# A change to a kernel

A Trainium2 kernel in raw Bass. Each change is traced through the code before it is run; then its result is given, and at the end why.

## The inputs

From the reference program:

~~~python
D_MODEL = 1024
BATCH = 1
SEQ = 256
DEPTH = 2
N_MIXERS = 4
Q_BLOCK = 128
GATHER_CHUNK = 16
MAX_POS_OFFSET = 4096
MLA_HEADS = 8
MLA_NOPE = 128
MLA_ROPE = 64
MLA_V = 128
MLA_Q_RANK = 256
MLA_KV_RANK = 256
ROPE_BASE = 10000.0
MOBA_HEADS = 8
MOBA_HD = 128
MOBA_BLOCK = 256
MOBA_TOPK = 3
NSA_HEADS = 8
NSA_GROUPS = 2
NSA_HD = 128
NSA_CMP_LEN = 32
NSA_CMP_STRIDE = 16
NSA_SEL_BLOCK = 64
NSA_SEL_TOPN = 16
NSA_WINDOW = 512
NSA_FORCE_BONUS = 100.0
SB_HEADS = 8
SB_HD = 128
D_FF = 2816
CONV_W = 3
LN_EPS = 1e-5
RMS_EPS = 1e-6
NEG = -1e30
TINY = 1e-30
DEEPNORM_ALPHA = (2 * DEPTH) ** 0.25
DEEPNORM_BETA = (8 * DEPTH) ** -0.25
HEAD_DIM = 64
A_Q_HEADS = 8
A_KV_HEADS = 2
A_GROUP = A_Q_HEADS // A_KV_HEADS
WINDOW = 128
BLOCK = 128
B_HEADS = 8
A_WIDTH = A_Q_HEADS * HEAD_DIM
A_KV_WIDTH = A_KV_HEADS * HEAD_DIM
B_WIDTH = B_HEADS * HEAD_DIM
ATTN_WIDTH = A_WIDTH + B_WIDTH
ATTN_IN = sum(ATTN_SPLITS)
REL_BUCKETS = 32
REL_MAX_EXACT = 16
REL_MAX_DIST = 128
LRU_BLOCKS = 8
def setup_inputs(seed=0):
    out = dict(first_inputs(seed))
    for name, value in second_inputs(seed + 1).items():
        if name != "x":
            out[name + "_2"] = value
    return out
def setup_inputs(seed=0):
    import zlib
    import numpy as np
    out = dict(_drawn_inputs(seed))
    spreads = {}
    factors = {'ffn_conv_b': 8.0,
     'mla_q_norm': 8.0,
     'mla_kv_norm': 8.0,
     'rel_bias_2': 8.0,
     'norm_g_2': 7.186,
     'ada_b_2': 3.603,
     'attn_sinks_2': 64.0,
     'attn_b_f_2': 4.105,
     'lru_conv_b_2': 6.17,
     'lru_w_a_2': 3.219,
     'lru_b_a_2': 64.0,
     'lru_b_x_2': 33.728}
    for name, (base, spread) in spreads.items():
        noise = np.random.default_rng([zlib.crc32(name.encode()), seed]).standard_normal(out[name].shape)
        drawn = base * np.exp(spread * noise) if base else spread * noise
        out[name] = __import__('jax').numpy.asarray(drawn.astype(out[name].dtype))
    for name, factor in factors.items():
        out[name] = (out[name] * factor).astype(out[name].dtype)
    return out
~~~

## The kernel

This version passes the check below. Parts that the changes do not touch are left out, as marked.

~~~python
from contextlib import ExitStack
import numpy as np
import concourse.bass as bass
from concourse import mybir
P = 128
D = 1024
KT = D // P
S = 256
QB = S // P
DFF = 2816
FT = DFF // P
FI = FT // 2
HEADS = 8
NOPE, ROPE, VD = 128, 64, 128
# ... lines 15 to 34 left out
RAW = 3
UNITS = 6
UL = 1024
AHEAD = UNITS - 1
# ... lines 39 to 89 left out
    def cols(key, src, n0, n=256, copies=1):
# ... lines 91 to 169 left out
def build(nc, w, consts, out):
    chunks = weight_stream(w)
    chunk_of = {key: n for n, (key, _, _) in enumerate(chunks)}
    row_tiles = [2 if key[0] in ("uq", "ukv", "ffo", "mla_o", "moba_o", "attn_o", "lru_o") else KT
                 for key, _, _ in chunks]
# ... lines 175 to 177 left out
    for n, (key, parts, _) in enumerate(chunks):
# ... lines 179 to 183 left out
    def unit0(*key):
        return 2 * chunk_of[key]
    landed, count = [], [0] * RAW
    for n, (key, parts, _) in enumerate(chunks):
# ... lines 188 to 192 left out
    for n, (_, _, parts) in enumerate(mods):
# ... lines 194 to 198 left out
    with ExitStack() as ctx:
# ... lines 200 to 202 left out
        def sem(name):
            if name not in sems:
                sems[name] = ctx.enter_context(nc.semaphore(name))
            return sems[name]
# ... lines 207 to 210 left out
        h_hi = sb("h_hi", [P, KT * S], F32R)
        h_lo = sb("h_lo", [P, KT * S], F32R)
        o_hi = sb("o_hi", [P, KT * S], F32R)
        o_lo = sb("o_lo", [P, KT * S], F32R)
# ... lines 215 to 217 left out
        qz = sb("qz", [P, KT * S])
        kk = sb("kk", [P, 12 * S])
        vv = sb("vv", [P, 2 * 12 * P])
        of = sb("of", [P, KT * S])
        bias = sb("bias", [P, 8 * S])
# ... lines 223 to 227 left out
        lncol = sb("lncol", [P, 12 * KT])
# ... lines 229 to 238 left out
        bank = [ctx.enter_context(nc.psum_tensor(f"bank{i}", [P, 512], F32)) for i in range(8)]
        def tiles(t, a, b):
            return t[:, a * S:b * S]
# ... lines 242 to 247 left out
        def const(at, n=1):
# ... lines 249 to 254 left out
        turns = bias[:, 4 * S:5 * S]
        pos_i = vv[:, 2048:2048 + S].bitcast(I32)
        alibi = [vv[:, (t * 12 + 8) * P:(t * 12 + 8) * P + CAUSAL] for t in range(2)]
        mask = const(C_MASK, CAUSAL)
        ident = const(C_ID, P)
# ... lines 260 to 266 stand in the diff
                           for g in range(1, NG)]
        mod_end = [1 + max(n for n, (h, _, _) in enumerate(mods) if h == g) for g in range(NG)]
# ... lines 269 to 311 left out
        def raw_unit(u):
            at = (u % 2) * unit_len[u - 1]
            return raw[:, u // 2 % RAW, at:at + unit_len[u]]
# ... lines 315 to 321 left out
        turn_of = {key: n for n, key in enumerate(turn_keys)}
# ... lines 323 to 330 stand in the diff
        }
        gate_raw = [None, tiles(qz, 0, 2), tiles(qz, 2, 4), tiles(kk, 0, 2)]
        row_units = {"mla_o": 5, "moba_o": 4, "attn_o": 2, "lru_o": 0}
# ... lines 334 to 345 left out
        def _(sp):
            def weights(n, halves=range(2)):
                key, parts, width = chunks[n]
                if key[0] in paired:
                    for i in halves:
                        src = parts[i][0]
                        dst = raw_unit(2 * n + i).rearrange("p (k c) -> p k c", c=src.shape[2])
                        sp.dma_start(dst, src).then_inc(sem(f"w_in{n % RAW}_{i}"), 16)
                    return
                dst = raw[:, n % RAW, 0:length[n]].rearrange("p (k c) -> p k c", c=width)
                rows = row_tiles[n] // 2
                for i, (src, at) in enumerate(parts):
                    if key[0] == "uq":
                        to = dst[:, i // 2, at:at + 4 * src.shape[3]].rearrange("p (h c) -> p h c", h=4)
                        sp.dma_start(to, src[:, 0]).then_inc(sem(f"w_in{n % RAW}_{i // 2}"), 16)
                    else:
                        for j in halves:
                            sp.dma_start(dst[:, j * rows:(j + 1) * rows, at:at + src.shape[2]],
                                         src[:, j * rows:(j + 1) * rows]).then_inc(sem(f"w_in{n % RAW}_{j}"), 16)
            def first_modulation(k):
                sp.dma_start(row_halves(first_slot(k)), first_half[k]).then_inc(sem(f"first_in{k}"), 16)
            for i, name in enumerate(("c", "c_2")):
# ... lines 368 to 391 stand in the diff
            for i in range(2):
# ... lines 393 to 399 stand in the diff
                    sp.wait_ge(sem("out_rows"), 2 * t + h + 1)
                    sp.dma_start(out[0, t * P:(t + 1) * P, 512 * h:512 * h + 512], qrows(t, h)).then_inc(
                        sem("stored"), 16)
            sp.wait_ge(sem("stored"), 64)
        N_PARAM = sum(len(rows) for rows in PB) - 2
        @block.gpsimd
        def _(pool):
# ... lines 407 to 414 left out
            for k in (1, 3, 5, 7):
                if k == 3:
                    pool.dma_start(x[:, :].rearrange("p (t f) -> p t f", t=2),
                                   w["x"][0].rearrange("(t p) f -> p t f", p=P)).then_inc(sem("x_in"), 16)
# ... lines 419 to 426 stand in the diff
            pool.dma_start(ebias, probT[0:8, 0:CAUSAL].rearrange("h (q j) -> h q j", q=1).broadcast_to(
# ... lines 428 to 430 left out
            def alibi_table(h):
                if h >= 2:
# ... lines 433 to 438 stand in the diff
            for h in range(2, HEADS - 1):
# ... lines 440 to 445 left out
            pool.memset(vv[:, :], 0.0).then_inc(sem("vv_zero"), 1)
# ... lines 447 to 449 left out
            for a in range(0, P, SKEW):
                src = bass.AP(ebias.tensor, P - 1 - a, [[CAUSAL - 1, SKEW], [SKEW * CAUSAL, 8], [1, S]])
                pool.dma_start(grid(bias[a:a + SKEW, :], 8), src).then_inc(sem("bias_in"), 16)
# ... lines 453 to 455 left out
            for i in range(2):
                pool.wait_ge(sem("rg_read"), 8 * i + 8)
                pool.wait_ge(sem("xc_ready"), 2 * i + 2)
                pool.tensor_tensor(tiles(vv, 4 * i, 4 * i + 4), tiles(vv, 4 * i, 4 * i + 4),
                                   tiles(kk, 4 * i, 4 * i + 4), ALU.mult).then_inc(sem("ix_ready"), 1)
        @block.tensor
# ... lines 462 to 469 stand in the diff
                return pe.matmul(dst, cut(lo(u)), a_hi, start=False, stop=last, skip_group_check=True)
            def token_product(dst, u, cut, a_hi, a_lo, first, last):
                pe.matmul(dst, a_hi, cut(hi(u)), start=first, stop=False, skip_group_check=True)
                pe.matmul(dst, a_hi, cut(lo(u)), start=False, stop=False, skip_group_check=True)
                return pe.matmul(dst, a_lo, cut(hi(u)), start=False, stop=last, skip_group_check=True)
            def columns_unit(key, i, dst, a, width=256, e=None):
                u = unit0(*key) + i
                step = min(width, P)
                start_unit(u)
# ... lines 479 to 485 stand in the diff
                                              tiles(a[0], kt, kt + 1), tiles(a[1], kt, kt + 1), kt == 0 and f == 0,
                                              kt == KT - 1)
                ins.then_inc(sem("w_used"), 1)
# ... lines 489 to 491 left out
            def token_unit(key, i, dst):
                u = unit0(*key) + i
                start_unit(u)
                for k in range(4):
                    kt = 4 * i + k
# ... lines 497 to 500 left out
                ins.then_inc(sem("w_used"), 1)
# ... lines 502 to 514 left out
            def fold(g, b, parts=range(4)):
                pe.wait_ge(sem("mod_summed"), mod_end[g])
                for part in parts[:mod_width[g] // (4 * P)]:
# ... lines 518 to 527 left out
                    ins.then_inc(sem("fold_turned"), 1)
                    fold_n[0] += 1
            def keep_busy(count):
                for _ in range(count):
                    pe.matmul(bank[0][:, 0:S], o_hi[:, 0:P], tiles(h_hi, 0, 1), start=True, stop=True,
                              skip_group_check=True)
            def norm_turns(n):
                src = x if norm_src[n] == "x" else qz
                i, p = turn_index[n], norm_projection[n]
                pe.wait_ge(sem("fold_summed"), fold_n[0])
# ... lines 538 to 565 left out
            def score(kind, scores, h):
# ... lines 567 to 571 left out
                for i, (q, k) in enumerate(ops):
                    pe.matmul(b[:, 0:P], q[:, 0:P], k[:, 0:P], start=i == 0, stop=i == len(ops) - 1,
                              skip_group_check=True)
                for i, (q, k) in enumerate(ops):
                    ins = pe.matmul(b[:, P:CAUSAL], q[:, P:S], k[:, 0:S], start=False, stop=i == len(ops) - 1,
                                    skip_group_check=True)
                ins.then_inc(sem("scores"), 1)
            def attention(kind, scores, value, pair, beside):
                h0 = HEAD[kind]
                for t in range(HEADS + 2):
# ... lines 582 to 593 left out
                    if t >= 2:
# ... lines 595 to 603 left out
                        pe.matmul(dst, value(h, 0), pt[:, 0:S], start=not (pair and h % 2), stop=False,
                                  skip_group_check=True)
                        ins = pe.matmul(dst[:, P:S], value(h, 1), pt[:, S:CAUSAL], start=False, stop=True,
                                        skip_group_check=True)
# ... lines 608 to 624 left out
                ins.then_inc(sem("w_used"), 1)
# ... lines 626 to 638 left out
                            ins.then_inc(sem("w_used"), 1)
                    ins.then_inc(sem("w_used" if (t, h) == BLOCKS[-1] else "acc_done"), 1)
# ... lines 641 to 668 left out
                                    ins.then_inc(sem("w_used"), 1)
# ... lines 670 to 678 left out
                            row_block(u0, (o_hi, o_lo), slot(u0), 1, 1, False, False).then_inc(sem("w_used"), 1)
                            row_block(u0 + 1, (o_hi, o_lo), slot(u0 + 1), 1, 1, False, True).then_inc(sem("w_used"), 1)
# ... lines 681 to 696 left out
            pe.wait_ge(sem("first_summed"), KT)
            for j in range(2):
                for i in range(4):
                    at = (8 * j + i) * P
                    ins = pe.transpose(bank[2 + j][:, i * P:(i + 1) * P], modsum[:, at:at + P], ident)
# ... lines 702 to 716 stand in the diff
                if j:
# ... lines 718 to 744 left out
            for i, at in enumerate((C_DUP, C_DUPS)):
# ... lines 746 to 768 stand in the diff
                pe.wait_ge(sem("c_rooted"), 2)
# ... lines 770 to 775 left out
            key_bank = [[bank[0], bank[1]], [bank[4], bank[5]]]
# ... lines 777 to 802 stand in the diff
                if h == 0:
# ... lines 804 to 915 left out
            def gates(i):
                for j in range(2):
# ... lines 918 to 926 left out
                    ins.then_inc(sem("w_used"), 1)
# ... lines 928 to 940 left out
            columns_chunk(("l_gate", 2), bank[l_gate_banks[2]], (h_hi, h_lo))
            columns_chunk(("l_gate", 3), bank[l_gate_banks[3]], (h_hi, h_lo))
            pe.wait_ge(sem("rg_read"), 16)
            pe.wait_ge(sem("turn_read"), turn_of[("l_gate", 1)] + 1)
# ... lines 945 to 956 stand in the diff
            def product(*key):
# ... lines 958 to 967 stand in the diff
                act.dma_start(gain_row[n], w["ln_g"][n // 2, n % 2:n % 2 + 1, :].broadcast_to([P, D])).then_inc(
# ... lines 969 to 971 left out
            def sqrt_table():
                act.activation(nst(0, N_DUMMY), ones[:, 0:1], ACT.Sqrt)
# ... lines 974 to 998 left out
            def evict(n):
# ... lines 1000 to 1005 left out
                for m in range(KT):
                    if m % 2 == 0:
                        act.wait_ge(sem("xn_turned"), 4 * i + m // 2 + 1)
                    act.activation(tiles(hf, m, m + 1), h_slot(m), ACT.Identity,
                                   bias=lncol[:, 16 * e + 8 + m:16 * e + 9 + m],
                                   scale=lncol[:, 16 * e + m:16 * e + m + 1]).then_inc(sem("h_evicted"), 1)
# ... lines 1012 to 1059 left out
            def attention(kind, pair, first, beside=lambda t: None):
                h0 = HEAD[kind]
                sc = SCALE[kind]
                units = beside_units[kind]
                for t in range(-1, HEADS + 2):
                    first(t)
                    if 1 <= t <= HEADS:
# ... lines 1067 to 1072 left out
                        act.activation(head_cols(probT, g % 2), bank[2][:, 0:CAUSAL], ACT.Copy).then_inc(
                            sem("probT_ready"), 1)
                    if t + 1 < HEADS:
# ... lines 1076 to 1079 left out
                        act.activation(p[:, 0:P], p[:, 0:P], ACT.Exp, bias=st[:, 2:3], scale=sc,
                                       accum_out=st[:, 4:5]).then_inc(sem("exped"), 1)
                        act.activation(p[:, P:CAUSAL], p[:, P:CAUSAL], ACT.Exp, bias=st[:, 3:4], scale=sc,
                                       accum_out=st[:, 5:6]).then_inc(sem("exped"), 1)
# ... lines 1084 to 1091 stand in the diff
                        if not pair:
                            act.wait_ge(sem("head_out"), h0 + h + 1)
                            act.activation(tiles(o_hi, h, h + 1), bank[3][:, 0:S], ACT.Copy).then_inc(
                                sem("o_hi_ready"), 1)
                        elif h % 2:
                            act.wait_ge(sem("head_out"), h0 + h + 1)
                            n = h // 2 + (4 if kind == "fgt" else 0)
                            act.activation(tiles(of, n, n + 1), bank[3][:, 0:S], ACT.Copy).then_inc(
                                sem("pair_read"), 1)
                    if t + 1 < HEADS:
# ... lines 1102 to 1105 left out
                        act.activation(p[:, 0:P], p[:, 0:P], ACT.Copy, scale=st[:, 6:7]).then_inc(
# ... lines 1107 to 1112 stand in the diff
                    n = l * FI + i
# ... lines 1114 to 1117 left out
                    for t in range(2):
                        f = 2 * i + t
                        s = 2 * (n % 2) + t
                        act.activation(tiles(conv, s, s + 1), bank[0][:, t * S:(t + 1) * S], ACT.Identity,
                                       bias=cb[:, f:f + 1], scale=w2[:, 2 * FT + f:2 * FT + f + 1]).then_inc(
# ... lines 1123 to 1160 left out
            for m in range(4):
                act.wait_ge(sem("x_turned"), 2 * m + 2)
                act.activation(tiles(qz, 2 * m, 2 * m + 2), bank[4 + m][:, :], ACT.Copy).then_inc(sem("x_copied"), 1)
            act.wait_ge(sem("params_turned"), 1)
            for b, rows in enumerate(PB):
# ... lines 1166 to 1183 stand in the diff
            def rank_squares(j):
                act.wait_ge(sem("w_used"), (4, 6)[j])
                act.activation(tiles(kk, 2 * j, 2 * j + 2), bank[j][:, :], ACT.Square).then_inc(sem("c_squared"), 1)
            def rank_root(j):
# ... lines 1188 to 1208 stand in the diff
            def ukv_out(j):
                for i, b in enumerate(((0, 1), (4, 5))[j]):
                    act.activation(tiles(kk, 4 * j + 2 * i, 4 * j + 2 * i + 2), bank[b][:, :], ACT.Copy).then_inc(
                        sem("ukv_copied"), 1)
                for t, b in enumerate(((2, 4), (6, 7))[j]):
# ... lines 1214 to 1227 stand in the diff
                    act.wait_ge(sem("w_used"), unit0("ukv", 1) + 2)
                    ukv_out(1)
            attention("mla", False, mla_first)
# ... lines 1231 to 1241 left out
            def moba_out(i):
# ... lines 1243 to 1250 left out
                act.activation(dst, src, ACT.Copy).then_inc(sem("turn_read"), 1)
            for i in range(9):
                product("moba_in", i)
# ... lines 1254 to 1260 stand in the diff
                    act.wait_ge(sem("w_used"), unit0("moba_in", 9) + t)
# ... lines 1262 to 1273 left out
            act.activation(prob[0:16, 0:S], b[0:16, 0:S], ACT.Identity, bias=bf[:, :]).then_inc(sem("turn_read"), 1)
            act.wait_ge(sem("f_abs"), 1)
            act.activation(prob[0:16, 2 * S:3 * S], prob[0:16, S:2 * S], ACT.Exp, scale=-1.0).then_inc(
                sem("f_exp"), 1)
            b = turned(("a_kv", 0))
            act.activation(tiles(kk, 8, 10), b[:, :], ACT.Copy).then_inc(sem("turn_read"), 1)
# ... lines 1280 to 1305 left out
                    act.wait_ge(sem("w_used"), unit0("b_q", 0) + t)
# ... lines 1307 to 1324 left out
                    act.wait_ge(sem("w_used"), unit0("a_gate", 1) + t)
# ... lines 1326 to 1341 left out
            def first_taps(m):
                b = turned(("xr", m))
                for t in range(2):
                    f = 2 * m + t
                    act.activation(tiles(kk, f, f + 1), b[:, t * S:(t + 1) * S], ACT.Identity,
# ... lines 1347 to 1353 stand in the diff
                act.wait_ge(sem("xc_full"), 2 * m + 2)
                act.activation(tiles(o_hi, 2 * m, 2 * m + 2), tiles(kk, 2 * m, 2 * m + 2), ACT.Copy).then_inc(
                    sem("xc_hi"), 1)
            def decay(i):
                a, b = 4 * i, 4 * i + 4
                act.wait_ge(sem("rate_ready"), 4 * i + 4)
                act.activation(tiles(bias, a, b), tiles(qz, a, b), ACT.Tanh).then_inc(sem("rate_tanh"), 1)
                act.wait_ge(sem("rate_tanh"), i + 1)
                act.activation(tiles(of, a, b), tiles(qz, a, b), ACT.Exp, scale=2.0).then_inc(sem("decay_exp"), 1)
                act.wait_ge(sem("decay_exp"), 2 * i + 1)
                act.activation(tiles(qz, a, b), tiles(qz, a, b), ACT.Exp).then_inc(sem("decay_exp"), 1)
            def gates_out(i):
                product("wax", i)
                for j, (dst, pb) in enumerate(((qz, "b_a"), (vv, "b_x"))):
                    for k in range(4):
                        n = 4 * i + k
                        act.activation(tiles(dst, n, n + 1),
                                       bank[gate_banks[i][j][k // 2]][:, (k % 2) * S:(k % 2 + 1) * S], ACT.Sigmoid,
                                       bias=pcol[pb][:, n:n + 1]).then_inc(sem("rg_read"), 1)
            def input_root(i):
                act.wait_ge(sem("ratio_ready"), i + 1)
                act.activation(tiles(of, 4 * i, 4 * i + 4), tiles(of, 4 * i, 4 * i + 4), ACT.Sqrt,
                               scale=-1.0).then_inc(sem("input_root"), 1)
# ... lines 1377 to 1411 left out
            sqrt_table()
            ahead(last_unit[5] + TAIL)
# ... lines 1414 to 1420 stand in the diff
                dve.wait_ge(sem("vec_step"), chain[0])
            def magnitude(dst, src):
                return dve.scalar_tensor_tensor(dst, src, -1.0, src, ALU.mult, ALU.max)
# ... lines 1424 to 1430 stand in the diff
            def product(*key):
                u = unit0(*key) + 1
                ahead(u + AHEAD)
                dve.wait_ge(sem("w_used"), u + 1)
# ... lines 1435 to 1438 left out
            def modulate(count):
                for n in range(mod_n[0], mod_n[0] + count):
                    g, k, _ = mods[n]
                    width = mod_width[g]
                    acc = modacc[g][:, 0:width]
                    ck = c_act[:, (8 if g >= 7 else 0) + k:(8 if g >= 7 else 0) + k + 1]
                    slot = mod_slot[n]
                    src = early_slot(n) if n in early else modraw[:, slot, 0:width]
                    if g == 0:
                        acc, src = of_half(modsum[:, :], 1), row_halves(src)
                    dve.wait_ge(sem(f"mod_early{n}" if n in early else f"mod_in{slot}"), mod_landed[n])
                    if k == 0:
                        if g in last_sum:
                            dve.wait_ge(sem("fold_turned"), parts_before[last_sum[g] + 1])
                        ins = dve.tensor_scalar(acc, src, ck, None, ALU.mult)
                    else:
                        dve.wait_ge(sem("mod_summed"), n)
                        ins = dve.scalar_tensor_tensor(acc, src, ck, acc, ALU.mult, ALU.add)
                    ins.then_inc(sem("mod_summed"), 1)
                mod_n[0] += count
            def fold(g, b, parts=range(4)):
                width = mod_width[g] // (4 * P)
                rows = row_parts.get(g, ())
                for part in parts[:width]:
# ... lines 1463 to 1469 left out
                    else:
                        at = 16 * g + 4 * part
                        dve.tensor_reduce(modc[:, at:at + 4], src.rearrange("p (i c) -> p i c", i=4),
                                          AX.X, ALU.add).then_inc(sem("fold_summed"), 1)
# ... lines 1474 to 1477 left out
                dve.wait_ge(sem("fold_summed"), fold_n[0])
# ... lines 1479 to 1483 left out
            def coefficients(e, shift, scale, gain=None, offset=None):
                cs, ct = lncol[:, 16 * e:16 * e + 8], lncol[:, 16 * e + 8:16 * e + 16]
                link(dve.tensor_scalar(cs, scale, 1.0, None, ALU.add))
                if offset is not None:
                    link(dve.tensor_tensor(ct, offset, cs, ALU.mult))
                    link(dve.tensor_tensor(ct, ct, shift, ALU.add))
                else:
                    link(dve.tensor_copy(ct, shift))
# ... lines 1492 to 1506 stand in the diff
                    ahead(min(u0 + 2 * i + 1 + AHEAD, u0 + KT - 1 + TAIL - 1))
                    after(i)
            def block_sum(p, b, layer):
                t, h = b // 2, b % 2
                if b == 0:
                    dve.wait_ge(sem("fold_summed"), fold_n[0])
                if b < 3:
                    dve.wait_ge(sem("acc_done"), 3 * p + b + 1)
                else:
                    dve.wait_ge(sem("w_used"), last_unit[p] + 1)
# ... lines 1517 to 1561 left out
                                      tiles(h_hi, m, m + 1).bitcast(F32), ALU.subtract).then_inc(sem("h_ready"), 1)
# ... lines 1563 to 1728 left out
            def angles():
# ... lines 1730 to 1737 left out
                dve.tensor_scalar(cos, cos, -1.0, np.pi / 2, ALU.mult, ALU.add).then_inc(sem("turned_angles"), 2)
# ... lines 1739 to 1741 left out
            for k in range(KT):
# ... lines 1743 to 1746 left out
                else:
                    dve.wait_ge(sem("first_summed"), k)
                    ins = dve.scalar_tensor_tensor(acc, src, c_act[:, k:k + 1], acc, ALU.mult, ALU.add)
                ins.then_inc(sem("first_summed"), 1)
            def first_coefficients(i):
                columns = of_half(modc[:, 0:16], i)
# ... lines 1753 to 1762 stand in the diff
                                  ALU.add).then_inc(sem("first_folded"), 1)
# ... lines 1764 to 1775 stand in the diff
                dve.tensor_reduce(modc[:, 4 * part:4 * part + 4], bank[4 + n][:, :].rearrange("p (i c) -> p i c", i=4),
                                  AX.X, ALU.add).then_inc(sem("fold_summed"), 1)
                fold_n[0] += 1
# ... lines 1779 to 1787 stand in the diff
            link(dve.tensor_copy(posq, posq_i[:, :]))
            link(dve.tensor_scalar(angle, pos, const(C_COL), None, ALU.mult))
            angles()
            def rank_normed(j):
                dve.wait_ge(sem("c_rooted"), j + 1)
# ... lines 1793 to 1813 stand in the diff
            link(dve.tensor_tensor(tiles(kk, 6, 7), bank[4][:, S:2 * S], sin, ALU.mult))
            link(dve.tensor_tensor(tiles(kk, 7, 8), tiles(kk, 5, 6), tiles(kk, 6, 7), ALU.add))
# ... lines 1816 to 1818 left out
            def rotate(j):
                dve.wait_ge(sem("q_swapped"), j + 1)
                link(dve.tensor_tensor(grid(tiles(kk, 8, 10), 2), grid(tiles(of, 4, 6), 2), row_times(cos, 2),
                                       ALU.mult))
                link(dve.tensor_tensor(grid(tiles(kk, 10, 12), 2), grid(bank[3][:, :], 2), row_times(sin, 2),
# ... lines 1824 to 1834 stand in the diff
                link(dve.tensor_scalar(dist[:, a:b], pos[:, 0:b - a], posq[:, t:t + 1], None, ALU.subtract))
# ... lines 1836 to 1844 stand in the diff
            def mla_after(t):
# ... lines 1846 to 1852 stand in the diff
                    fold(2, (0, 1))
                    coefficients(1, mod8(1, 1), mod8(2, 0), pcol["ln_g"][:, 0:8], pcol["ln_b"][:, 0:8])
            out_projection("mla_o", after_mla)
# ... lines 1856 to 1977 left out
                dve.wait_ge(sem("w_used"), u + 1)
# ... lines 1979 to 2081 left out
~~~

## The check

Each version is built for the chip and then run in the instruction-level simulator with its race detector on. The run must end, and the outputs must be finite and agree with the reference within bounds. A version can fail by a data race, a semaphore race, a deadlock, NaN or inf, wrong values, a read of memory that it has not written, or a refusal by the build. The simulator fills memory that was never written with NaN and refuses most reads of bytes that still belong to an earlier tile.

## Change 1, to the kernel above

~~~diff
--- before.py
+++ after.py
@@ -260,7 +260,7 @@
         half = [const(C_COL + 2), const(C_COL + 3)]
         hf = kk[:, 4 * S:12 * S]
         conv = kk[:, 8 * S:12 * S]
-        ranks = kk[:, 8 * S:12 * S]
+        ranks = [vv[:, at:at + S] for at in (8 * P, 10 * P, 20 * P, 22 * P)]
         gated = kk[:, 4 * S:8 * S]
         modacc = [of[:, :] if g in (3, 5, 7) else kk[:, 8 * S:12 * S] if g == 2 else modsum[:, :] for g in range(NG)]
         mod_width = [D] + [max(sum(src.shape[1] for src, _ in parts) for h, _, parts in mods if h == g)
@@ -323,8 +323,9 @@
         bank_of = {key: bank[b] for key, b in zip(turn_keys, turn_banks)}
         turn_before = {key: max([i + 1 for i in range(n) if turn_banks[i] == turn_banks[n]], default=0)
                        for n, key in enumerate(turn_keys)}
+        split0 = unit0("mla_o", 0)
         beside_units = {
-            "mla": {t: unit0("ukv", 1) + t for t in range(2)} | {t: unit0("mla_o", 0) + t - 4 for t in range(4, 9)},
+            "mla": {t: split0 + t + 1 - AHEAD for t in range(-1, 9)},
             "moba": {t: unit0("moba_in", 9) + t for t in range(6)} | {t: unit0("moba_o", 0) + t - 6 for t in range(6, 10)},
             "swa": {t: unit0("b_q", 0) + t for t in range(10)},
             "fgt": {t: unit0("a_gate", 1) + t for t in range(6)} | {t: unit0("attn_o", 0) + t - 7 for t in (7, 8)},
@@ -368,24 +369,27 @@
                 sp.dma_start(prow[8 * i:8 * i + 8, 0:P],
                              w[name].rearrange("a (n q) -> (a n) q", q=P)).then_inc(sem("c_in"), 16)
             sp.dma_start(cst[:, C_ID:C_ID + P], consts[:, C_ID:C_ID + P]).then_inc(sem("ident_in"), 16)
-            for k in (0, 2, 4):
+            for k in (0, 2, 4, 6):
                 first_modulation(k)
-            weights(0, (0,))
-            first_modulation(6)
-            weights(0, (1,))
-            weights(1)
+            weights(0)
+            weights(1, (0,))
             for n in (0, 2, 4, 6):
-                if n:
-                    sp.wait_ge(sem("first_summed"), n - 1)
+                sp.wait_ge(sem("first_summed"), max(n - 1, 5))
                 sp.dma_start(row_halves(early_slot(n)), mods[n][2][0][0]).then_inc(sem(f"mod_early{n}"), 16)
+            weights(1, (1,))
             weights(2)
             sp.dma_start(pos_i, w["positions"].broadcast_to([P, S])).then_inc(sem("pos_in"), 16)
             sp.dma_start(posq_i[:, :], w["positions"][0].rearrange("(t p) -> p t", p=P), allow_slow_non_contiguous=True).then_inc(sem("pos_in"), 16)
             sp.dma_start(cst[:, C_COL:C_BUCKET], consts[:, C_COL:C_BUCKET]).then_inc(sem("columns_in"), 16)
             sp.dma_start(prob[0:BUCKETS + 1, 0:2 * S],
                          consts[0:BUCKETS + 1, C_BUCKET:C_END]).then_inc(sem("buckets_in"), 16)
+            def free_chunk(n):
+                if 2 * (n - RAW) < split0:
+                    sp.wait_ge(sem("w_used"), 2 * (n - RAW) + 2)
+                else:
+                    sp.wait_ge(sem("w_lo_ready"), 2 * (n - RAW) + 2 - split0)
             for n in (RAW, RAW + 1):
-                sp.wait_ge(sem("w_lo_ready"), 2 * (n - RAW) + 2)
+                free_chunk(n)
                 weights(n)
             sp.dma_start(cst[:, P:C_COL], consts[:, P:C_COL]).then_inc(sem("const_in"), 16)
             sp.dma_start(sinks[:, :], w["attn_sinks_2"].broadcast_to([P, 8])).then_inc(sem("attn_in"), 16)
@@ -393,7 +397,7 @@
                 sp.dma_start(bf[8 * i:8 * i + 8, :], w["attn_b_f_2"].rearrange("a b -> b a"), allow_slow_non_contiguous=True).then_inc(
                     sem("attn_in"), 16)
             for n in range(RAW + 2, len(chunks)):
-                sp.wait_ge(sem("w_lo_ready"), 2 * (n - RAW) + 2)
+                free_chunk(n)
                 weights(n)
             for t in range(2):
                 for h in range(2):
@@ -419,8 +423,7 @@
                 pool.dma_start(row_halves(first_slot(k)), first_half[k]).then_inc(sem(f"first_in{k}"), 16)
             pool.dma_start(relb[0:BUCKETS, :], w["rel_bias_2"]).then_inc(sem("relb_in"), 16)
             for n in (1, 3, 5, 7):
-                if n > 1:
-                    pool.wait_ge(sem("first_summed"), n - 1)
+                pool.wait_ge(sem("first_summed"), min(n + 4, KT))
                 pool.dma_start(row_halves(early_slot(n)), mods[n][2][0][0]).then_inc(sem(f"mod_early{n}"), 16)
             modulation(KT, KT + 2)
             pool.wait_ge(sem("bias_row"), 1)
@@ -433,6 +436,7 @@
                     pool.wait_ge(sem("shifted"), 8 + h - 1)
                 pool.tensor_scalar(alibi[h % 2], dist, -(2.0 ** -(h + 1)) / SCALE["moba"], None,
                                    ALU.mult).then_inc(sem("alibi"), 1)
+            pool.wait_ge(sem("w_used"), unit0("ukv", 1) + 2)
             alibi_table(0)
             alibi_table(1)
             modulation(4 * KT, 7 * KT - 3)
@@ -462,8 +466,10 @@
         def _(pe):
             fold_n = [0]
             def start_unit(u):
-                pe.wait_ge(sem("w_hi_ready"), u + 1)
-                pe.wait_ge(sem("w_lo_ready"), u + 1)
+                pe.wait_ge(sem("w_hi_ready"), u + 1 - split0)
+                pe.wait_ge(sem("w_lo_ready"), u + 1 - split0)
+            def start_whole(u):
+                pe.wait_ge(sem(f"w_in{u // 2 % RAW}_{u % 2}"), landed[u // 2])
             def feature_product(dst, u, cut, a_hi, a_lo, first, last):
                 pe.matmul(dst, cut(hi(u)), a_hi, start=first, stop=False, skip_group_check=True)
                 pe.matmul(dst, cut(hi(u)), a_lo, start=False, stop=False, skip_group_check=True)
@@ -479,7 +485,7 @@
                 for k in range(4):
                     kt = 4 * i + k
                     if e is not None:
-                        pe.wait_ge(sem("h_ready"), 8 * e + kt + 1)
+                        pe.wait_ge(sem("h_ready"), 8 * e - 8 + kt + 1)
                     for f in range(width // step):
                         at = k * width + f * step
                         ins = feature_product(dst[0:step, f * S:(f + 1) * S], u, lambda r: r[:, at:at + step],
@@ -702,15 +708,15 @@
                 ins.then_inc(sem("first_turned"), 1)
             def mla_unit(u, dst, i, width=256):
                 step = min(width, P)
-                start_unit(u)
+                start_whole(u)
                 for k in range(4):
                     kt = 4 * i + k
-                    pe.wait_ge(sem("h_ready"), kt + 1)
+                    pe.wait_ge(sem("h_full"), kt + 1)
                     for f in range(width // step):
                         at = k * width + f * step
-                        ins = feature_product(dst[0:step, f * S:(f + 1) * S], u, lambda r: r[:, at:at + step],
-                                              tiles(h_hi, kt, kt + 1), tiles(h_lo, kt, kt + 1), kt == 0 and f == 0,
-                                              kt == KT - 1)
+                        ins = pe.matmul(dst[0:step, f * S:(f + 1) * S], raw_unit(u)[:, at:at + step],
+                                        tiles(hf, kt, kt + 1), start=kt == 0 and f == 0, stop=kt == KT - 1,
+                                        skip_group_check=True)
                 ins.then_inc(sem("w_used"), 1)
             def rank_sum(j):
                 pe.wait_ge(sem("c_squared"), j + 1)
@@ -746,23 +752,18 @@
                 ins = pe.matmul(bank[4][:, i * S:(i + 1) * S], cst[0:64, at:at + P], tiles(kk, 4, 5)[0:64, :],
                                 start=True, stop=True)
             ins.then_inc(sem("kr_spread"), 1)
-            pe.wait_ge(sem("c_ready"), 1)
+            pe.wait_ge(sem("c_full"), 2)
             def uq(j):
                 u0 = unit0("uq", j)
                 if j:
                     pe.wait_ge(sem("uq_copied"), 3)
                 for u in (u0, u0 + 1):
-                    start_unit(u)
+                    start_whole(u)
                     kt = u - u0
-                    a = tiles(o_hi, kt, kt + 1), tiles(o_lo, kt, kt + 1)
-                    for h in range(4):
-                        feature_product(bank[5 + h // 2][:, (h % 2) * S:(h % 2 + 1) * S], u,
-                                        lambda r: r[:, h * P:(h + 1) * P], *a, kt == 0 and h % 2 == 0, kt == 1)
-                    for r2 in range(2):
-                        ins = feature_product(
-                            bank[7][:, r2 * S:(r2 + 1) * S], u,
-                            lambda r: r[:, (4 + r2) * P:(5 + r2) * P],
-                            *a, kt == 0 and r2 == 0, kt == 1)
+                    for i in range(6):
+                        ins = pe.matmul(bank[5 + i // 2][:, (i % 2) * S:(i % 2 + 1) * S],
+                                        raw_unit(u)[:, i * P:(i + 1) * P], ranks[kt], start=kt == 0 and i % 2 == 0,
+                                        stop=kt == 1, skip_group_check=True)
                     ins.then_inc(sem("w_used"), 1)
             def swap(j):
                 pe.wait_ge(sem("uq_copied"), 3 * j + 3)
@@ -777,26 +778,26 @@
             value_bank = [[bank[2], bank[4]], [bank[6], bank[7]]]
             def ukv_unit(j, kt):
                 u = unit0("ukv", j) + kt
-                start_unit(u)
+                start_whole(u)
                 if j == 0:
+                    pe.wait_ge(sem("c_full"), 4)
                     pe.wait_ge(sem("kr_ready"), 1)
                 else:
                     pe.wait_ge(sem("ukv_copied"), 4)
                     pe.wait_ge(sem("uq_copied"), 6)
-                a = tiles(o_hi, 2 + kt, 3 + kt), tiles(o_lo, 2 + kt, 3 + kt)
+                a = ranks[2 + kt]
                 for h in range(4):
-                    feature_product(key_bank[j][h // 2][:, (h % 2) * S:(h % 2 + 1) * S], u,
-                                    lambda r: r[:, h * 256:h * 256 + P], *a, kt == 0 and h % 2 == 0, kt == 1)
+                    pe.matmul(key_bank[j][h // 2][:, (h % 2) * S:(h % 2 + 1) * S],
+                              raw_unit(u)[:, h * 256:h * 256 + P], a, start=kt == 0 and h % 2 == 0, stop=kt == 1,
+                              skip_group_check=True)
                 for t in range(2):
-                    ins = token_product(
-                        value_bank[j][t][:, :], u,
-                        lambda r: r.rearrange("p (h c) -> p h c", h=4)[:, :, NOPE:256],
-                        a[0][:, t * P:(t + 1) * P], a[1][:, t * P:(t + 1) * P], kt == 0, kt == 1)
+                    ins = pe.matmul(value_bank[j][t][:, :], a[:, t * P:(t + 1) * P],
+                                    raw_unit(u).rearrange("p (h c) -> p h c", h=4)[:, :, NOPE:256],
+                                    start=kt == 0, stop=kt == 1, skip_group_check=True)
                 ins.then_inc(sem("w_used"), 1)
             uq(0)
+            ukv_unit(0, 0)
             swap(0)
-            pe.wait_ge(sem("c_ready"), 2)
-            ukv_unit(0, 0)
             ukv_unit(0, 1)
             uq(1)
             def mla_scores(h):
@@ -945,12 +946,12 @@
             out_projection("lru_o", 10)
         @block.scalar
         def _(act):
-            nxt = [0]
+            nxt = [split0]
             def ahead(u):
                 while nxt[0] <= min(u, NU - 1):
                     v = nxt[0]
                     act.wait_ge(sem(f"w_in{v // 2 % RAW}_{v % 2}"), landed[v // 2])
-                    if v >= UNITS:
+                    if v >= split0 + UNITS:
                         act.wait_ge(sem("w_used"), v - UNITS + 1)
                     act.activation(hi(v), raw_unit(v), ACT.Copy).then_inc(sem("w_hi_ready"), 1)
                     nxt[0] += 1
@@ -958,10 +959,6 @@
                 u = unit0(*key) + 1
                 ahead(u + AHEAD)
                 act.wait_ge(sem("w_used"), u + 1)
-            def h_high(e, m, src):
-                act.activation(tiles(h_hi, m, m + 1), tiles(src, m, m + 1), ACT.Identity,
-                               bias=lncol[:, 16 * e + 8 + m:16 * e + 9 + m],
-                               scale=lncol[:, 16 * e + m:16 * e + m + 1]).then_inc(sem("h_hi_ready"), 1)
             def gate_bias(p):
                 act.dma_start(grow[:, :], gate_row[p].broadcast_to([P, D])).then_inc(sem("grow_in"), 16)
             def ln_rows(n):
@@ -1084,8 +1081,6 @@
                         if kind == "swa":
                             act.activation(st[:, 8:10], st[:, 2:4], ACT.Exp,
                                            bias=sinks[:, t + 1:t + 2]).then_inc(sem("sink_ready"), 1)
-                    if t in units:
-                        ahead(units[t] + AHEAD)
                     beside(t)
                     if t >= 2:
                         h = t - 2
@@ -1107,6 +1102,8 @@
                             sem("prob_part"), 1)
                         act.activation(p[:, P:CAUSAL], p[:, P:CAUSAL], ACT.Copy, scale=st[:, 7:8]).then_inc(
                             sem("prob_ready"), 1)
+                    if t in units:
+                        ahead(units[t] + AHEAD)
             def ffn(l):
                 w2, cb = pcol[f"conv_w{l}"], pcol[f"conv_b{l}"]
                 for i in range(FI):
@@ -1166,18 +1163,14 @@
                 n = sum(r[1] for r in rows)
                 act.activation(cols[:, b * P:b * P + n], bank[b // 4][:, (b % 4) * P:(b % 4) * P + n],
                                ACT.Copy).then_inc(sem("cols_ready"), 1)
-            ahead(0)
-            def first_rows(i, at):
+            def first_rows(i):
                 act.wait_ge(sem("first_coefs"), i + 1)
                 for m in range(4 * i, 4 * i + 4):
                     act.activation(tiles(hf, m, m + 1), tiles(qz, m, m + 1), ACT.Identity, bias=lncol[:, 8 + m:9 + m],
                                    scale=lncol[:, m:m + 1]).then_inc(sem("h_full"), 1)
-                    h_high(0, m, qz)
-                    if m in at:
-                        ahead(at[m])
-            first_rows(0, {1: 1, 3: 2})
-            ahead(4)
-            first_rows(1, {6: AHEAD})
+            first_rows(0)
+            first_rows(1)
+            sqrt_table()
             act.wait_ge(sem("bias_turned"), 1)
             act.activation(probT[0:8, 0:2 * S], bank[3][0:8, :], ACT.Copy, scale=1 / SCALE["swa"]).then_inc(
                 sem("bias_row"), 1)
@@ -1188,21 +1181,13 @@
                 act.wait_ge(sem("c_summed"), j + 1)
                 act.activation(tiles(rstd, j, j + 1), bank[3][:, j * S:(j + 1) * S], ACT.Sqrt, bias=RMS_EPS,
                                scale=1.0 / MLA_RANK).then_inc(sem("c_rooted"), 1)
-            def rank_high(j):
-                act.wait_ge(sem("c_full"), 2 * j + 2)
-                act.activation(tiles(o_hi, 2 * j, 2 * j + 2), tiles(ranks, 2 * j, 2 * j + 2), ACT.Copy).then_inc(
-                    sem("c_hi"), 1)
             rank_squares(0)
             rank_root(0)
             act.wait_ge(sem("w_used"), 5)
             act.activation(tiles(kk, 4, 5)[0:64, :], bank[2][0:64, 0:S], ACT.Copy).then_inc(sem("kr_copied"), 1)
             rank_squares(1)
-            ahead(UNITS)
             rank_root(1)
-            rank_high(0)
-            ahead(UNITS + 1)
             gate_bias(0)
-            rank_high(1)
             act.wait_ge(sem("turned_angles"), 2)
             act.activation(cos, cos, ACT.Sin).then_inc(sem("rotary"), 1)
             act.activation(sin, sin, ACT.Sin, scale=const(C_COL + 1)).then_inc(sem("rotary"), 1)
@@ -1214,14 +1199,14 @@
                     at = (t * 12 + 4 * j) * P
                     act.activation(vv[:, at:at + 4 * P], bank[b][:, :], ACT.Copy).then_inc(sem("ukv_copied"), 1)
             for j in range(2):
-                product("uq", j)
+                act.wait_ge(sem("w_used"), unit0("uq", j) + 2)
                 act.activation(tiles(qz, 4 * j, 4 * j + 2), bank[5][:, :], ACT.Copy).then_inc(sem("uq_copied"), 1)
                 act.activation(tiles(qz, 4 * j + 2, 4 * j + 4), bank[6][:, :], ACT.Copy).then_inc(sem("uq_copied"), 1)
                 if j:
                     act.wait_ge(sem("q_rotated"), 1)
                 act.activation(tiles(of, 4, 6), bank[7][:, :], ACT.Copy).then_inc(sem("uq_copied"), 1)
                 if j == 0:
-                    product("ukv", 0)
+                    act.wait_ge(sem("w_used"), unit0("ukv", 0) + 2)
                     ukv_out(0)
             def mla_first(t):
                 if t == 2:
@@ -1254,7 +1239,7 @@
                 moba_out(i)
                 if i == 0:
                     act.wait_ge(sem("x_updated"), 1)
-                    act.wait_ge(sem("h_ready"), 24)
+                    act.wait_ge(sem("h_ready"), 16)
                     ln_rows(1)
             def moba_first(t):
                 if t in (2, 4, 6):
@@ -1347,7 +1332,7 @@
                                    bias=pcol["conv2_b"][:, f:f + 1],
                                    scale=pcol["conv2_w"][:, 24 + f:25 + f]).then_inc(sem("xc_started"), 1)
                 if m == 1:
-                    act.wait_ge(sem("h_ready"), 48)
+                    act.wait_ge(sem("h_ready"), 40)
                     act.dma_start(final_row, w["final_g_2"].rearrange("(o f) -> o f", o=1).broadcast_to(
                         [P, D])).then_inc(sem("final_in"), 16)
             def branch_high(m):
@@ -1414,7 +1399,7 @@
             rms_norm(6, 5)
         @block.vector
         def _(dve):
-            nxt, mod_n, fold_n, chain = [0], [0], [0], [0]
+            nxt, mod_n, fold_n, chain = [split0], [0], [0], [0]
             def link(ins):
                 chain[0] += 1
                 ins.then_inc(sem("vec_step"), 1)
@@ -1424,7 +1409,7 @@
             def ahead(u):
                 while nxt[0] <= min(u, NU - 1):
                     v = nxt[0]
-                    dve.wait_ge(sem("w_hi_ready"), v + 1)
+                    dve.wait_ge(sem("w_hi_ready"), v + 1 - split0)
                     dve.tensor_tensor(lo(v), raw_unit(v), hi(v).bitcast(F32), ALU.subtract).then_inc(
                         sem("w_lo_ready"), 1)
                     nxt[0] += 1
@@ -1492,15 +1477,6 @@
                 if gain is not None:
                     link(dve.tensor_tensor(cs, cs, gain, ALU.mult))
                 dve.nop().then_inc(sem("coefs"), 1)
-            def h_full(e, m, src):
-                dve.tensor_scalar(tiles(hf, m, m + 1), src, lncol[:, 16 * e + m:16 * e + m + 1],
-                                  lncol[:, 16 * e + 8 + m:16 * e + 9 + m], ALU.mult, ALU.add).then_inc(
-                                      sem("h_full"), 1)
-            def h_low(e, m):
-                dve.wait_ge(sem("h_full"), 8 * e + m + 1)
-                dve.wait_ge(sem("h_hi_ready"), 8 * e + m + 1)
-                dve.tensor_tensor(tiles(h_lo, m, m + 1), tiles(hf, m, m + 1),
-                                  tiles(h_hi, m, m + 1).bitcast(F32), ALU.subtract).then_inc(sem("h_ready"), 1)
             def out_projection(name, after=lambda i: None):
                 u0 = unit0(name, 0)
                 for i in range(row_units[name] // 2, 4):
@@ -1753,10 +1729,6 @@
                 link(dve.tensor_tensor(columns, columns, of_half(pcol["mod_b"][:, 0:16], i), ALU.add))
                 link(dve.tensor_scalar(lncol[:, 4 * i:4 * i + 4], modc[:, 8 + 4 * i:12 + 4 * i], 1.0, None, ALU.add))
                 dve.tensor_copy(lncol[:, 8 + 4 * i:12 + 4 * i], modc[:, 4 * i:4 * i + 4]).then_inc(sem("first_coefs"), 1)
-            def first_rows(i):
-                for m in range(4 * i, 4 * i + 4):
-                    h_low(0, m)
-            ahead(0)
             for j in range(2):
                 dve.wait_ge(sem("first_turned"), j + 1)
                 dve.tensor_reduce(modc[:, 8 * j:8 * j + 4], bank[2 + j][:, :].rearrange("p (i c) -> p i c", i=4), AX.X,
@@ -1764,12 +1736,7 @@
             dve.wait_ge(sem("first_folded"), 2)
             dve.wait_ge(sem("cols_ready"), 5)
             first_coefficients(0)
-            for m, u in ((0, 0), (1, 1), (2, 1), (3, 2)):
-                modulate(1)
-                h_low(0, m)
-                ahead(u)
-            modulate(KT - 4)
-            ahead(3)
+            modulate(KT)
             for part in (1, 3):
                 n = fold_n[0]
                 dve.wait_ge(sem("fold_turned"), n + 1)
@@ -1779,9 +1746,6 @@
             dve.wait_ge(sem("fold_summed"), 2)
             first_coefficients(1)
             dve.nop().then_inc(sem("coefs"), 1)
-            for m, u in ((4, 3), (5, 4), (6, 4), (7, AHEAD)):
-                h_low(0, m)
-                ahead(u)
             dve.wait_ge(sem("pos_in"), 16 * 2)
             dve.wait_ge(sem("columns_in"), 16)
             link(dve.tensor_copy(pos, pos_i))
@@ -1793,21 +1757,13 @@
                 link(dve.reciprocal(tiles(rstd, j, j + 1), tiles(rstd, j, j + 1)))
                 g = pcol["kv_norm" if j else "q_norm"]
                 for m in range(2):
-                    dve.scalar_tensor_tensor(tiles(ranks, 2 * j + m, 2 * j + m + 1), bank[j][:, m * S:(m + 1) * S],
+                    dve.scalar_tensor_tensor(ranks[2 * j + m], bank[j][:, m * S:(m + 1) * S],
                                              g[:, m:m + 1], tiles(rstd, j, j + 1), ALU.mult,
                                              ALU.mult).then_inc(sem("c_full"), 1)
-            def rank_low(j):
-                dve.wait_ge(sem("c_hi"), j + 1)
-                dve.tensor_tensor(tiles(o_lo, 2 * j, 2 * j + 2), tiles(ranks, 2 * j, 2 * j + 2),
-                                  tiles(o_hi, 2 * j, 2 * j + 2).bitcast(F32), ALU.subtract).then_inc(
-                                      sem("c_ready"), 1)
+            modulate(1)
             rank_normed(0)
-            ahead(UNITS)
-            rank_low(0)
-            ahead(UNITS + 1)
+            modulate(1)
             rank_normed(1)
-            rank_low(1)
-            modulate(1)
             dve.wait_ge(sem("rotary"), 2)
             dve.wait_ge(sem("kr_spread"), 1)
             link(dve.tensor_tensor(tiles(kk, 5, 6), bank[4][:, 0:S], cos, ALU.mult))
@@ -1824,11 +1780,7 @@
                                        ALU.mult))
                 dve.tensor_tensor(tiles(of, 2 * j, 2 * j + 2), tiles(kk, 8, 10), tiles(kk, 10, 12),
                                   ALU.add).then_inc(sem("q_rotated"), 1)
-            product("uq", 0)
             modulate(1)
-            rotate(0)
-            modulate(1)
-            product("ukv", 0)
             dve.wait_ge(sem("const_in"), 16)
             causal = lambda t: (mask[:, 0:P], mask[:, P:CAUSAL])
             for t, (a, b) in enumerate(((0, P), (P, CAUSAL))):
@@ -1836,9 +1788,8 @@
                 link(magnitude(dist[:, a:b], dist[:, a:b]))
                 dve.tensor_tensor(dist[:, a:b], dist[:, a:b], mask[:, a:b], ALU.subtract).then_inc(
                     sem("dist_ready"), 1)
-            modulate(1)
-            product("uq", 1)
-            modulate(1)
+            rotate(0)
+            modulate(3)
             def mla_beside(t):
                 if t == 1:
                     rotate(1)
@@ -1846,7 +1797,7 @@
                 if t == 3:
                     fold(1, (4, 5, 6, 7))
                 if 0 <= t < 9:
-                    modulate(2 if t in (5, 7) else 1)
+                    modulate(2 if t == 5 else 1)
             attention("mla", False, causal, mla_beside, mla_after)
             def after_mla(i):
                 if i == 3:
~~~

### Trace

1. Hunks in order.
- `ranks` moves from kk 8S:12S to four S-wide views of vv.
- `split0 = unit0("mla_o", 0)` is new, and the "mla" entry of `beside_units` is rewritten.
- SP: the order of the first weight halves, stronger `first_summed` waits, `free_chunk`.
- Pool: stronger `first_summed` waits, and a `w_used` wait before `alibi_table(0)`.
- PE: `start_unit` is offset by split0; `start_whole` is new; mla, uq and ukv units become single matmuls from raw, hf and ranks; `h_ready` is rebased by 8; `ukv_unit(0, 0)` precedes `swap(0)`.
- ACT: conversion starts at split0; `h_high` and `rank_high` go; `sqrt_table()` is added; `ahead` moves to the end of each attention step; `h_ready` 24→16 and 48→40.
- DVE: conversion starts at split0; `h_low` and `rank_low` go; `modulate` calls, `dist` and `rotate(0)` move.

2. Unit numbering. Is split0 14? ACT waits `w_used` 4, 5, 6 for the down-projection results, so units 0–5 are chunks 0–2. Then uq0 is 6–7, ukv0 8–9, uq1 10–11, ukv1 12–13. The new PE order uq(0), ukv(0,0), swap(0), ukv(0,1), uq(1) still increments `w_used` in unit order. This fits split0 = 14, with ukv 1 complete at 14.

3. Raw slots, RAW = 3. `free_chunk(3)` waits `w_used` ≥ 2, chunk 4 ≥ 4, chunk 5 ≥ 6, chunk 6 ≥ 8, chunk 9 ≥ 14. For chunk 10, 2·7 = 14 is not below 14, so it waits `w_lo_ready` ≥ 16−14 = 2, which is units 14 and 15 split. In the early range the only reader of raw is PE, and `w_used` sits on its last matmul. In the later range DVE's subtraction reads raw after ACT's copy (`w_hi_ready`). No slot is overwritten while it is read.

4. Can an increment of the next chunk satisfy `start_whole`? Chunk n+3 shares `w_in` with chunk n, but is issued only after PE has passed both of chunk n's waits and used them. The full cumulative `landed` count is awaited. The Trainium skill's DMA page says only the full count means that all data landed, and that two DMAs in flight on one semaphore can mislead; here those of chunks n and n+3 are apart.

5. SP progress. The first early modulation needs `first_summed` ≥ 5. first_modulation 0, 2, 4, 6 are issued before it by SP, and pool issues 1, 3, 5, 7 before its own such waits. DVE's loop of KT depends on those. The new thresholds 5, 5, 5, 5 and 5, 7, 8, 8 are each at least the old 0, 1, 3, 5 and 0, 2, 4, 6, so whatever slot reuse they guard stays guarded.

6. hf lives in kk tiles 4–11 and PE now reads it. Does ACT's write of `tiles(kk, 4, 5)` at `w_used` 5 hit a live read? That is hf tile 0. The order of the six units is left out. The thresholds (bank 0 complete at 4, bank 2 at 5, bank 1 at 6) fit three i = 0 units first, so the sixth unit reads hf 4–7 only. rank_squares writes kk 0–3, outside hf. DVE's kk 5–7 follow `kr_spread`, after the kr copy. rotate(0) writes kk 8–11 after `q_swapped`, behind all mla units in PE order. The old ranks at kk 8–11 would have overlapped hf 4–7 while unit 5 ran; the move removes that.

7. ranks in vv, in units of P: 8–10, 10–12, 20–22, 22–24. vv ends at 24P, so all are in bounds. pos_i is 16–18. ukv_out writes 0–4, 12–16, 4–8, 16–20, all disjoint. alibi is 8–11 and 20–23, which overlaps; pool's new wait `unit0("ukv", 1) + 2` = 14 means PE's last read of ranks has completed. The memset of vv follows on the same pool queue. First write before first read: DVE's `c_full` increments reach 2 before uq(0) and 4 before ukv(0,0).

8. PSUM. uq(0) writes banks 5–7 after `c_full` 2. ACT's copies of banks 4–7 precede rank_root, and DVE's reductions of `bank[4 + n]` precede rank_normed. ukv(0,0) writes 0, 1, 2, 4: DVE's reads of 0 and 1 are covered by `c_full` 4, while bank 2's copy and bank 4's products precede `kr_ready`. The start flags stay once per bank at kt = 0 with an even half, so, as the PSUM page describes, first_mm clears bits that later slices overwrite and then accumulate onto. Both operands are fp32 in SBUF, at most 512 columns moving.

9. Cycle from moving ukv(0,0) before swap(0)? It needs `kr_ready`: DVE reaches it after `rotary`, ACT reaches `rotary` before the uq copies, and `kr_spread` is earlier on PE. rotate(0) now follows `const_in`, which SP issues after chunk 4 (`w_used` 4). ACT's second uq copy waits `q_rotated` 1, and rotate(0) needs only swap(0). No cycle. Mod 10 needs pool past `bias_row`, which ACT raises without DVE's later work.

10. modulate counts. Old: 8+5 before attention, 11 inside, 24. New: 8+6, 10 inside, 24. Group 2's first product (mod 16) writes kk 8S:12S at t = 2 rather than 3; DVE's rotate(1) at t = 1 comes earlier on that queue, and what DVE waits for between the two is in its attention body, which is left out. The other modacc for group 1 is modsum, untouched by this.

11. `ahead` in mla. Values are split0+t+1: 14 at t = −1, 19 at t = 4, 20 at t = 5, 23 at t = 8; t ≥ 4 matches the old 15+t. Unit 20 waits `w_used` 15, later in the step than before, so ACT's own outputs are less withheld. Could DVE wait for these conversions before giving st[6:8], which ACT now needs first? DVE's attention body is left out, so this stays open.

12. Conversions. Units 14–19 take fresh slots; unit 20 = split0+6 is the first to wait. `w_hi_ready` and `w_lo_ready` are offset by 14 in ACT's producer order, DVE, PE and SP alike. `h_ready` loses exactly e = 0's 8: 24→16, 48→40, `8 * e - 8`.

13. Removed writers: h_hi, h_lo and the early o_hi and o_lo. `keep_busy` reads `o_hi[:, 0:P]` and `tiles(h_hi, 0, 1)`. o_hi is refilled by mla attention, but h_hi's first printed e = 0 write is gone. A call before the next norm fills h_hi would read whatever it held. The calls, and whether a staging slot lies in h_hi, are left out. `sqrt_table()` reads `ones`, whose writer is also left out; ACT has by then passed `first_coefs`, after DVE's early work.

14. Weighing. Every printed wait, count and range agrees. The riskiest new access is PE reading ranks in the alibi area, closed by `pool.wait_ge(sem("w_used"), unit0("ukv", 1) + 2)`. Remaining risks are an unwritten h_hi in keep_busy (G), then the ahead order against DVE (D); neither follows from printed lines. The forecast is a pass, with moderate confidence.

Verdict before the run: it passes the check (chance of passing: 60 in 100).

### Result

The version read memory that it had not written, or went out of bounds.

~~~text
RuntimeError: Attempt to read data for sbuf tensor h_hi (id: 10) accessed memory that's uninitialized
~~~

## Trying a fix

Step 13 names this read: `h_hi (id: 10)` is likely `tiles(h_hi, 0, 1)` in `keep_busy`, called before the next norm. Deleting `h_high` removed its first writer. The filler needs operands already loaded; `ident`, which earlier transposes read, also avoids depending on `o_hi`.

~~~diff
--- before.py
+++ after.py
@@ -536,5 +536,5 @@
             def keep_busy(count):
                 for _ in range(count):
-                    pe.matmul(bank[0][:, 0:S], o_hi[:, 0:P], tiles(h_hi, 0, 1), start=True, stop=True,
+                    pe.matmul(bank[0][:, 0:P], ident, ident, start=True, stop=True,
                               skip_group_check=True)
             def norm_turns(n):
~~~

`ident` arrives early by DMA, and no printed line overwrites it, so `keep_busy` no longer needs `h_hi` or `o_hi`. It writes a subset of the same columns of `bank[0]`, and no semaphore or space total changes. The remaining risks are another `h_hi` reader in left-out lines, and the order of ACT's `ahead` against DVE left open in step 11, which this stop may have hidden. A pass is more likely than not. Chance of passing: 77 in 100.

The patched version passed the check.

The run confirms that the `keep_busy` operand was the fault and that `ident` is loaded in time; the patched version was not run on a chip. It cures the read and adds no order, but narrows the filler from S columns to P. That no printed line overwrites `ident` rests on the value of `C_ID`, which is not printed. Writing `tiles(h_hi, 0, 1)` once, with the first call ordered after that write, would be another repair; it was not run.

## Why change 1 failed

The stated check refuses a plain matmul's read of memory that was never written, even when the product is unused. Before the change, `h_high(0, m, qz)` had filled the tile before the filler ran.

On a chip the product appears to be discarded: it goes to `bank[0]` with `start=True`, and the repair changes its value and still passes. By the PSUM page, a later `first_mm` write overwrites rather than adds.

The trace in hindsight. Step 13 reached the place, then set it aside because the calls are left out; step 14 said "neither follows from printed lines" and forecast a pass.

What went unchecked was the filler's purpose against the new first write. The printed body of `keep_busy` has no wait, and beside `norm_turns` it likely fills PE's idle time before a norm's output exists. The remaining `h_hi` producers are not printed and serve e ≥ 1, as `8 * e - 8` shows: the first `h_ready` now comes from a later norm, likely the one the filler precedes. Step 14's "Every printed wait, count and range agrees" is no answer to this read, which has no wait in `keep_busy` itself; the forecast of a pass is what proved false.

The second suspicion, step 11's conversion order against DVE, is still in the patched version, which ends without deadlock, so it is no fault in the simulator.

To carry over. When a change deletes the first writer of a buffer, list every remaining reader, dummy warm-up matmuls included, and find each one's new first write and what orders the read after it. A filler with no wait on the data can run before that write.
